# A change to a kernel

A Trainium2 kernel in raw Bass. Each change is traced through the code before it is run; then its result is given, and at the end why.

## The inputs

From the reference program:

~~~python
D_MODEL = 1024
BATCH = 1
SEQ = 256
DEPTH = 2
CTX_LEN = 256
GRID_W = 64
HEAD_DIM = 64
ROPE_THETA = 10000.0
QBLK = 128
EPS = 1e-6
A_HEADS = (D_MODEL // 2) // HEAD_DIM
A_KV_HEADS = A_HEADS // 4
A_WIDTH = A_HEADS * HEAD_DIM
B_WIDTH = D_MODEL - A_WIDTH
CONV_WIDTH = 31
AB_IN = A_WIDTH + 2 * A_KV_HEADS * HEAD_DIM + 2 * B_WIDTH
C_HEADS = (D_MODEL // 2) // HEAD_DIM
C_KV_HEADS = C_HEADS // 4
C_WIDTH = C_HEADS * HEAD_DIM
WINDOW = 128
D_WIDTH = D_MODEL - C_WIDTH
POOL_SIZES = (2, 4, 8, 16)
POOL_GROUP_WIDTH = D_WIDTH // len(POOL_SIZES)
CD_IN = C_WIDTH + 2 * C_KV_HEADS * HEAD_DIM + D_WIDTH
N_EXPERT_GROUPS = 4
EXPERTS_PER_GROUP = 8
N_EXPERTS = N_EXPERT_GROUPS * EXPERTS_PER_GROUP
TOP_K_INNER = 2
D_EXPERT = D_MODEL // 2
MOE_BLOCK = 128
NSA_HEADS = 8
NSA_KV_GROUPS = 1
NSA_HPG = NSA_HEADS // NSA_KV_GROUPS
SB_HEADS = 4
SB_HEAD_DIM = 128
ROPE_THETA_2 = 500000.0
ROT_DIM = HEAD_DIM // 4
CMP_BLOCK = 32
CMP_STRIDE = 16
CMP_HIDDEN = 256
SEL_BLOCK = 64
def setup_inputs(seed=0):
    out = dict(first_inputs(seed))
    for name, value in second_inputs(seed + 1).items():
        if name != "x":
            out[name + "_2"] = value
    return out
def setup_inputs(seed=0):
    import zlib
    import numpy as np
    out = dict(_drawn_inputs(seed))
    spreads = {}
    factors = {'ln1_g': 5.877,
     'q_norm_a': 8.0,
     'k_norm_a': 8.0,
     'conv_b': 13.86,
     'conv_ln_g': 18.039,
     'conv_ln_b': 18.31,
     'q_norm_c': 28.703,
     'k_norm_c': 26.235,
     'sink_c': 8.0,
     'pool_scale': 20.15,
     'rt_grp_b': 33.964,
     'rt_exp_b': 25.531,
     'ln2_g': 4.93,
     'norm_g_2': 2.929,
     'cmp_pe_2': 4.852}
    for name, (base, spread) in spreads.items():
        noise = np.random.default_rng([zlib.crc32(name.encode()), seed]).standard_normal(out[name].shape)
        drawn = base * np.exp(spread * noise) if base else spread * noise
        out[name] = jnp.asarray(drawn.astype(out[name].dtype))
    for name, factor in factors.items():
        out[name] = (out[name] * factor).astype(out[name].dtype)
    return out
~~~

## The kernel

This version passes the check below. Parts that the changes do not touch are left out, as marked.

~~~python
from contextlib import ExitStack
import concourse.bass as bass
from concourse import mybir
F32 = mybir.dt.float32
I32 = mybir.dt.int32
U32 = mybir.dt.uint32
ALU = mybir.AluOpType
ACT = mybir.ActivationFunctionType
AX_X = mybir.AxisListType.X
P = 128
D = 1024
KC = D // P
NX = 256
TG = 2
QT = NX // P
# ... lines 16 to 27 left out
NG, NE, DE = 4, 32, 512
EC = DE // P
RL = NG + NE
SLOTS = 64
# ... lines 32 to 40 left out
COL_SB = 512 + 6 * 64 + 24
COL_MG = COL_SB + 3 * 512
TWO_PI = 6.283185307179586
# ... lines 44 to 50 stand in the diff
          ("sink", HEADS), ("pool_scale", BC), ("rt_w", 2 * KC * RL), ("rt_b", 2 * RL)]
CONSTS = [("ident", P), ("headones", P), ("rot_a", P), ("swap", P), ("rot_b", P), ("dup0", P), ("dup1", P),
          ("tri_strict", P), ("negtri", P), ("trineg", P), ("band1", P), ("m01", P), ("iota", P),
          ("cos", NX), ("sin", NX), ("maskc", QT * NCMP), ("visc", QT * NCMP), ("invf", 1), ("eps", 1), ("fold", 2)]
LPARAMS = [("norm_g", 4 * KC), ("pe", 2 * (CB // 2)), ("w2", 2 * 2 * 64)]
# ... lines 56 to 61 left out
RING = 6
SLAB = 4096
def hybrid_program(nc, xT_in, params_in, consts_in, invcnt_in, lparams_in, pos_in, mod_w, w_in_ab, w_out_ab, w_in_cd,
                   w_out_cd, pool_w, ex_gate, ex_up, ex_down, w_in_2, cmp_w1, w_nsa_o, w_sb_o, w_out_2, w_ff1, w_ff2,
                   outT, y_rows):
    po, n_par = offsets(PARAMS)
    co, n_con = offsets(CONSTS)
    lo, n_lp = offsets(LPARAMS)
    ctx = ExitStack()
    with ctx:
        def sb(name, shape, dt=F32):
            return ctx.enter_context(nc.sbuf_tensor(name, shape, dt))
        def sem(name):
            return ctx.enter_context(nc.semaphore(name))
        ring = sb("ring", [P, RING, SLAB])
        xT = sb("xT", [P, TG, KC, NX])
        hT = sb("hT", [P, TG, KC, NX])
        cat = sb("cat", [P, 8, 512])
        sqb = sb("sqb", [P, 4, 512])
        E = sb("E", [P, 9216])
        par = sb("par", [P, n_par])
        con = sb("con", [P, n_con])
        lpar = sb("lpar", [P, n_lp])
        ones = sb("ones", [P, P])
        negones = sb("negones", [P, P])
        mneg = sb("mneg", [P, P])
        stdv = sb("stdv", [P, 512])
        modv = sb("modv", [P, 2, 48, 2])
        scale1 = sb("scale1", [P, 2, KC, 2])
        scale2 = sb("scale2", [P, 2, KC, 2])
        condv = sb("condv", [P, KC, 32])
        mrow = E[:, 6144:6656]
# ... lines 94 to 97 left out
        ps = ctx.enter_context(nc.psum_tensor("ps", [P, 8, 512], F32))
        def pc(name, a=0, n=None):
            at, w = po[name]
            return par[:, at + a:at + (w if n is None else a + n)]
        def cc(name):
            at, w = co[name]
            return con[:, at:at + w]
# ... lines 105 to 110 stand in the diff
        qk = e3(0, QKC, 512)
        kswap = E[:, 2560:3072]
        vtok = e3(3072, 4, P)
        GP = NX + 2 * HALO
        gpad = E[:, 3584:3584 + BC * TG * GP].rearrange("p (c g t) -> p c g t", c=BC, g=TG)
# ... lines 116 to 122 left out
        NTM = 4
# ... lines 124 to 133 left out
        lg = E[:, 8192:8336].rearrange("p (n r) -> p n r", n=NTM)
# ... lines 135 to 139 left out
        cum = e3(8496, 4, NE)
        M1 = e3(8624, 3, NTM * NE)
        gi8 = sb("gi8", [P, NTM, 8], U32)
        ei8 = sb("ei8", [P, NTM, 8], U32)
        slotf = sb("slotf", [P, NTM, 2])
        sloti = sb("sloti", [P, NTM * 2], I32)
# ... lines 146 to 162 left out
        trig = sb("trig", [P, 2, NX])
        cos2, sin2 = trig[:, 0, :], trig[:, 1, :]
# ... lines 165 to 179 left out
        cond_ready = sem("cond_ready")
        mod_mm = sem("mod_mm")
        mod_ev = sem("mod_ev")
        mod_fold = sem("mod_fold")
        mod_ready = sem("mod_ready")
        sq_ready = sem("sq_ready")
        ssq_mm = sem("ssq_mm")
        std_ready = sem("std_ready")
        rstd_ready = sem("rstd_ready")
        xn_ready = sem("xn_ready")
        h_ready = sem("h_ready")
# ... lines 191 to 222 left out
        out_mm = sem("out_mm")
        x_ready = sem("x_ready")
        dchain = sem("dve_chain")
# ... lines 226 to 235 left out
        for l in range(2):
# ... lines 237 to 239 left out
            moe[l]["w_in"] = [sem(f"w_in{r}_{l}") for r in range(RING)]
        stored_all = sem("stored_all")
        yg_in = [[sem(f"yg_in{l}{n}") for n in range(NTM if l == 0 else QT)] for l in range(2)]
# ... lines 243 to 245 left out
        mix_ready = sem("mix_ready")
        yt_mm = sem("yt_mm")
# ... lines 248 to 254 stand in the diff
        r2_ready = sem("r2_ready")
        cmp_mm = sem("cmp_mm")
# ... lines 257 to 271 left out
        wo_mm = sem("wo_mm")
# ... lines 273 to 276 left out
        xo_ready = sem("xo_ready")
# ... lines 278 to 282 left out
        spnop = sem("spnop")
# ... lines 284 to 288 left out
        MOD0 = 4
# ... lines 290 to 298 left out
        AB_IN, AB_OUT = MOD0, len(stream_a) - 2
        def mod_at(j):
            return j if j < MOD0 else j + 4
        NA, NB_ = len(stream_a), len(stream_b)
# ... lines 303 to 314 left out
        P2N, WON = 34, 16
# ... lines 316 to 339 left out
        def _(sp):
            sp.dma_start(con[:, :], consts_in).then_inc(inputs_in, 16)
            sp.dma_start(par[:, :], params_in).then_inc(inputs_in, 16)
            sp.dma_start(xT[:, :, :, :], xT_in).then_inc(inputs_in, 16)
            sp.dma_start(E[:, 0:NX].bitcast(I32), pos_in).then_inc(inputs_in, 16)
            def static_loads(stream, n0):
                for j, (src, shape, _used) in enumerate(stream):
                    n = n0 + j
                    if j >= RING:
                        s, v = stream[j - RING][2]
                        sp.wait_ge(s, v)
                    sp.dma_start(slab(n, shape), src).then_inc(slab_in[n % RING], 16)
                    if stream is stream_b and j == NB_ - 1:
                        sp.wait_ge(h_ready, 3 * KC)
                        sp.dma_start(invcnt, invcnt_in).then_inc(invcnt_ready, 16)
            def expert_stream(l, before):
                sems = moe[l]
                sp.wait_ge(plan_ready, l + 1)
                pairs = sp.value_load(blki[0:1, MAXB:MAXB + 1], min_val=1, max_val=MAXB // 2)
                for s, v in before:
                    sp.wait_ge(s, v)
                with sp.Fori(0, pairs) as i:
# ... lines 362 to 365 left out
                    for w in range(3):
                        if w < 2:
                            sp.wait_ge(sems["gu_mm"], 2 * i + w + 1)
                        else:
                            sp.wait_ge(sems["y_mm"], i + 1)
                        sp.sem_inc(spnop, 1)
                        for u in range(2):
                            src, shape = loads[u][w]
                            sp.dma_start(slab(2 * w + u, shape), src).then_inc(sems["w_in"][2 * w + u], 16)
                sp.wait_ge(sems["gu_mm"], 2 * pairs + 2)
                sp.sem_inc(spnop, 1)
                sp.wait_ge(sems["y_mm"], pairs + 1)
# ... lines 378 to 385 stand in the diff
                    if j < RING:
                        last = USED2 - 1 - (USED2 - 1 - j) % RING
                        sp.wait_ge(wo_mm, i * WON + KC + last - J_F2 + 1)
                    else:
                        s, per, v = slabs[j - RING][2]
# ... lines 391 to 402 stand in the diff
            return row.rearrange("p (g t) -> p g t", g=TG)
        def src_of(full, k):
            return xT[:, :, k, :] if full else xT[:, 0, k, :]
        def hsrc(full, k):
            return hT[:, :, k, :] if full else hT[:, 0, k, :]
# ... lines 408 to 414 left out
        def _(act):
            chain = [0]
            def link(ins):
                chain[0] += 1
# ... lines 419 to 441 stand in the diff
                act.activation(dst, src, func, **kw).then_inc(proj_ev, 1)
            def qsq(g, c, w):
# ... lines 444 to 446 left out
                act.activation(sqb[:, g % 2, 0:w], qk[:, c, 0:w], ACT.Square).then_inc(qsq_ready, 1)
            def qstd(g, w):
# ... lines 449 to 451 left out
                act.activation(sqb[:, 2 + g % 2, 0:w], ps[:, 5, 0:w], ACT.Sqrt, bias=eps, scale=1.0 / DH).then_inc(qstd_ready, 1)
# ... lines 453 to 458 left out
            def attend_pt(n, u, nblk):
                act.wait_ge(tr_mm, n + 1)
                act.activation(probT[:, u, 0:nblk, :], ps[:, 2 + u, 0:nblk * P].rearrange("p (b q) -> p b q", b=nblk),
                               ACT.Copy).then_inc(pt_ready, 1)
            proj_n = {"qk": {}}
# ... lines 464 to 479 stand in the diff
                    evac(base + c, qk[:, c, 0:wc], ps[:, c % 4, 0:wc])
                    proj_n["qk"][g0 + c] = base + c + 1
# ... lines 482 to 498 left out
                act.wait_ge(swap_mm, layer + 1)
                act.activation(kswap, ps[:, 6, :], ACT.Copy).then_inc(swap_ev, 1)
                units = attention_units(layer)
                for s in range(len(units) + 1):
                    if s < len(units):
# ... lines 504 to 509 left out
                        else:
                            attend_exp(n, u, [((0, 512), 0)], SC_A)
                            if layer == 1:
                                act.activation(es[:, u, :], pc("sink", h, 1), ACT.Exp, bias=nb[:, u, 0:1]).then_inc(sink_ready, 1)
                    if full and 1 <= s <= 24 - MOD0:
                        act.wait_ge(mod_mm, MOD0 + s)
                        act.activation(mrow, ps[:, 6, :], ACT.Copy).then_inc(mod_ev, 1)
# ... lines 517 to 524 left out
                if full:
                    act.wait_ge(cd_ready, 1)
                    for c in range(BC):
                        act.activation(sqb[:, c, :], cat[:, 4 + c, :], ACT.Square).then_inc(csq_ready, 1)
                    act.wait_ge(cvar_mm, 1)
                    act.activation(stdv[:, :], ps[:, 5, :], ACT.Sqrt, bias=eps, scale=1.0 / 512).then_inc(cstd_ready, 1)
                    for c in range(BC):
# ... lines 532 to 539 stand in the diff
                if h % 2 == 1 and last:
                    act.wait_ge(pv_mm, n + 1)
                    w = 512 if layer == 0 else NX
                    act.activation(cat[:, h // 2, 0:w], ps[:, 4 + (h // 2) % 2, 0:w], ACT.Copy).then_inc(o_ready, 1)
            def experts(l):
                nt = NTM if l == 0 else QT
                sems = moe[l]
                for q in range(2 * nt):
                    act.wait_ge(ht_mm, (0, 2 * NTM)[l] + q + 1)
                    act.activation(htok[:, q // 2, (q % 2) * 512:(q % 2) * 512 + 512], ps[:, 4 + q % 3, :], ACT.Copy).then_inc(ht_ev, 1)
# ... lines 550 to 555 left out
                act.sem_inc(sems["y_ready"], 1)
                act.sem_inc(sems["y_stored"], 16)
                def gathered(count):
                    act.wait_ge(sems["xg_mm"], count)
                    act.activation(xg, ps[:, 0:2, :].rearrange("p b (k s) -> p (b k) s", s=PAIR), ACT.Copy).then_inc(sems["xg_ready"], 1)
                gathered(1)
                with act.Fori(0, pairs) as i:
# ... lines 563 to 567 left out
                    act.activation(yb, ps[:, 6:8, :].rearrange("p a b -> p (a b)"), ACT.Copy).then_inc(sems["y_ready"], 1)
                    act.wait_ge(sems["y_ready"], i + 2)
                    act.dma_start(y_rows[bass.ds(i * PAIR, PAIR), :], yb).then_inc(sems["y_stored"], 16)
                act.wait_ge(sems["y_stored"], 16 * pairs + 16)
                act.sem_inc(stored_all, 1)
            block1(0)
            experts(0)
            block1(1)
# ... lines 576 to 585 stand in the diff
                for n in range(4):
                    ev2(n, qp[:, n, :], ps[:, n % 4, 0:NX]).then_inc(p2_ev, 1)
                for n in range(4, 7):
                    ev2(n, kv[:, n - 4, :], ps[:, n % 4, 0:NX]).then_inc(p2_ev, 1)
                ev2(7, vsw, ps[:, 3, 0:NX].rearrange("p (n d) -> p n d", n=QT))
                ev2(7, gates[:, :, :], ps[:, 3, NX:NX + 48].rearrange("p (n d) -> p n d", n=QT), ACT.Sigmoid).then_inc(p2_ev, 1)
                for n in range(8, 12):
                    ev2(n, sbq[:, n - 8, :], ps[:, n % 4, 0:NX], scale=SC_B).then_inc(p2_ev, 1)
# ... lines 594 to 600 left out
                act.activation(hcmp[:, :, :], ps[:, 6, 0:64].rearrange("p (v c) -> p v c", v=4), ACT.Copy).then_inc(cmp_ready, 1)
# ... lines 602 to 606 left out
                act.activation(scmp, scmp, ACT.Exp, scale=SC_A).then_inc(pce_ready, 1)
                act.wait_ge(pct_mm, i + 1)
                act.activation(pcT, ps[:, 4, :].rearrange("p (b q) -> p b q", b=4), ACT.Copy).then_inc(pct_ready, 1)
# ... lines 610 to 613 left out
                act.activation(spl, spl, ACT.Exp, scale=-1.0).then_inc(sb_act, 1)
                act.wait_ge(sb_act, 5 * i + 2)
                act.activation(spl, spl, ACT.Ln, bias=1.0).then_inc(sb_act, 1)
# ... lines 617 to 619 left out
                act.activation(osb, ps[:, 0:SBH, 0:NX], ACT.Copy).then_inc(sb_act, 1)
                for s in range(2 * HEADS + 2):
# ... lines 622 to 629 left out
                    if s >= 2 and (s - 2) % 4 == 3:
                        n, c = 40 + 16 * i + s - 2, (s - 2) // 4
                        act.wait_ge(pv_mm, n + 1)
                        act.activation(onsa[:, c, :], ps[:, 4 + c % 2, 0:NX], ACT.Copy).then_inc(o_ready, 1)
                def out_norm(c):
                    for m in range(KC):
                        act.wait_ge(wo_mm, WON + WON * i + KC * c + m + 1)
                        if m >= 4:
                            act.wait_ge(nss_mm, WON * i + KC * c + m - 3)
                        act.activation(yres[:, m, :], ps[:, m % 4, 0:NX], ACT.Copy)
                        act.activation(sqb[:, m % 4, 0:NX], ps[:, m % 4, 0:NX], ACT.Square).then_inc(nsq_ready, 1)
# ... lines 641 to 648 stand in the diff
                        act.wait_ge(ffh_ready, 32 * i + m - 3)
                    act.activation(sqb[:, m % 4, 0:NX], ps[:, m % 4, 0:NX], ACT.Relu).then_inc(f1_ev, 1)
# ... lines 651 to 654 left out
        def _(pe):
            def take_slab(n, shape):
                pe.wait_ge(slab_in[n % RING], 16 * (n // RING + 1))
                return slab(n, shape)
            def mm_chunk(out, w, m0, rhs, nk=KC, start=True, stop=True):
# ... lines 660 to 670 stand in the diff
                    pe.wait_ge(mod_ev, j)
                for k in range(KC):
                    q = k % 4
                    ins = pe.matmul(ps[32 * q:32 * q + 32, 6, :], condv[:, k, :], w[:, k, :], start=k < 4, stop=k >= 4)
                ins.then_inc(mod_mm, 1)
            def mod_columns(j):
                pe.wait_ge(mod_ev, j + 1)
                bank, at = (5, 8 * j) if j < MOD0 else (7, 8 * (j - MOD0))
                for m in range(4):
                    ins = pe.matmul(ps[:, bank, at + 2 * m:at + 2 * m + 2], mrow[:, m * P:m * P + P], cc("fold"), start=True, stop=True)
                ins.then_inc(mod_fold, 1)
            def qss(g, c, w):
# ... lines 683 to 685 left out
                pe.matmul(ps[:, 5, 0:w], cc("headones"), sqb[:, g % 2, 0:w], start=True, stop=True).then_inc(qss_mm, 1)
# ... lines 687 to 691 left out
            def block1(layer):
                full = layer == 0
# ... lines 694 to 699 stand in the diff
                        pe.wait_ge(proj_ev, base + n - 3)
                w = take_slab(n0, (KC, 512))
                wq = 512 if full else NX
                for c in range(QC):
                    mm_chunk(ps[:, c, 0:wq], w, c * P, lambda k: hsrc(full, k)).then_inc(proj_mm, 1)
                w = take_slab(n0 + 1, (KC, 512))
                bank_free(4)
                mm_chunk(ps[:, 0, :], w, 0, lambda k: hsrc(True, k)).then_inc(proj_mm, 1)
# ... lines 708 to 713 left out
                for n in range(8):
# ... lines 715 to 717 left out
                    if full or n < BC:
                        bank_free(6 + n)
                        mm_chunk(ps[:, (6 + n) % 4, 0:wq], w, (m % 4) * P, lambda k: hsrc(full, k)).then_inc(proj_mm, 1)
                    if n < QKC:
                        qss(g0 + n, n, 512 if n == QC else wq)
                    if 1 <= n <= QKC:
                        qrot(g0 + n - 1, n - 1)
                pe.wait_ge(rope_ready, g0 + QKC)
# ... lines 726 to 731 stand in the diff
                        n, h, kind = units[s]
                        if s >= 2:
# ... lines 734 to 755 left out
                    if s >= 2:
# ... lines 757 to 760 left out
                        if ch >= 2 and h % 2 == 0 and kind == 0:
                            pe.wait_ge(o_ready, 4 * layer + ch - 1)
# ... lines 763 to 773 left out
                if full:
                    mod_columns(23)
                    pe.wait_ge(conv_ready, 1)
                    for c in range(BC):
# ... lines 778 to 787 stand in the diff
                    pe.wait_ge(pool_ready, BC)
                    for g in range(BC):
                        ins = pe.matmul(ps[:, 6 + g // 2, (g % 2) * NX:(g % 2) * NX + NX], wp[:, g, :], pt_pool[:, g, :], start=True, stop=True)
# ... lines 791 to 804 stand in the diff
                    pe.wait_ge(pt_ready, n - 1)
                for b, (c0, c1) in enumerate(blocks):
                    ins = pe.transpose(ps[:, 2 + u, b * P:b * P + P], prob[:, u, c0:c1], ident)
                ins.then_inc(tr_mm, 1)
            def experts(l):
                nt = NTM if l == 0 else QT
                sems = moe[l]
                pe.wait_ge(h_ready, KC * (2 * l + 2))
# ... lines 813 to 820 left out
                for q in range(2 * nt):
                    if q >= 3:
                        pe.wait_ge(ht_ev, (0, 2 * NTM)[l] + q - 2)
# ... lines 824 to 835 left out
                pe.wait_ge(ht_ev, (2 * NTM, 2 * NTM + 2 * QT)[l])
                pairs = pe.value_load(blki[0:1, MAXB:MAXB + 1], min_val=1, max_val=MAXB // 2)
                pe.sem_inc(sems["gu_mm"], 2)
                pe.sem_inc(sems["y_mm"], 1)
# ... lines 840 to 873 left out
                for n in range(nt):
                    t = (0, NTM)[l] + n
                    pe.wait_ge(mix_ready, t + 1)
                    if n >= 2:
                        pe.wait_ge(x2_ready, t - 1)
# ... lines 879 to 890 stand in the diff
            experts(1)
            def layer2(i):
                call = 4 + 2 * i
                def take(j, shape):
                    pe.wait_ge(slab_in[j % RING], slab2_count(i, j))
# ... lines 896 to 898 left out
                pe.wait_ge(h_ready, KC * call + KC)
# ... lines 900 to 903 left out
                def chunks(n, j, count, width=512):
                    w = take(j, (KC, width))
                    for c in range(count):
                        bank_free(n + c)
                        mm_chunk(ps[:, (n + c) % 4, 0:NX], w, c * P, hn).then_inc(p2_mm, 1)
# ... lines 909 to 1017 left out
                for m in range(KC):
# ... lines 1019 to 1021 left out
                    mm_chunk(ps[:, m % 4, NX:512], ws, m * P, lambda k: osb[:, k, :], 4).then_inc(y2_mm, 1)
                def out_norm(c, chunk):
                    for m in range(KC + 1):
                        if m < KC:
                            if m >= 4:
                                pe.wait_ge(nsq_ready, WON * i + KC * c + m - 3)
                            chunk(m).then_inc(wo_mm, 1)
                        if m >= 1:
                            pe.wait_ge(nsq_ready, WON * i + KC * c + m)
                            pe.matmul(ps[:, 7, 0:NX], ones[:, :], sqb[:, (m - 1) % 4, 0:NX], start=m == 1, stop=m == KC).then_inc(nss_mm, 1)
# ... lines 1032 to 1035 left out
                pe.wait_ge(h_ready, KC * call + 2 * KC)
                for j in range(8):
                    w = take(J_F1 + j, (KC, 512))
                    for c in range(4):
                        m = 4 * j + c
                        if m >= 4:
                            pe.wait_ge(f1_ev, 32 * i + m - 3)
                        mm_chunk(ps[:, m % 4, 0:NX], w, c * P, hn).then_inc(f1_mm, 1)
                pe.wait_ge(ffh_ready, 32 * i + 32)
# ... lines 1045 to 1051 stand in the diff
        def _(dve):
            chain = [0]
            def link(ins):
                chain[0] += 1
                ins.then_inc(dchain, 1)
                dve.wait_ge(dchain, chain[0])
            def step(ins, back):
                chain[0] += 1
                ins.then_inc(dchain, 1)
# ... lines 1061 to 1073 stand in the diff
            dve.memset(negones[:, :], -1.0)
            dve.memset(pcp[:, :, :, :], 0.0)
            dve.memset(vblk[:, :, :], 0.0)
            dve.wait_ge(inputs_in, 16 * n_in)
            dve.tensor_scalar(mneg[:, :], cc("m01"), 1.0, -NEG, ALU.subtract, ALU.mult).then_inc(setup_done, 1)
            ang, kf = sqb[:, 0, 0:NX], sqb[:, 1, 0:NX]
            link(dve.tensor_copy(ang, E[:, 0:NX].bitcast(I32)))
            link(dve.tensor_scalar(ang, ang, cc("invf"), None, ALU.mult))
            link(dve.tensor_scalar(kf, ang, 1.0 / TWO_PI, None, ALU.mult))
            link(dve.tensor_scalar(kf, kf, MAGIC, None, ALU.add))
            link(dve.tensor_scalar(kf, kf, MAGIC, None, ALU.subtract))
            for part in (C1, C2, C3):
                link(dve.scalar_tensor_tensor(ang, kf, -part, ang, ALU.mult, ALU.add))
            link(dve.tensor_scalar(cos2, ang, TWO_PI / 4, None, ALU.add))
            link(dve.tensor_scalar(kf, cos2, TWO_PI / 2, -TWO_PI, ALU.is_gt, ALU.mult))
            link(dve.tensor_tensor(cos2, cos2, kf, ALU.add))
            link(dve.tensor_scalar(cos2, cos2, 3.1415925, -3.1415925, ALU.min, ALU.max))
            dve.tensor_scalar(sin2, ang, 3.1415925, -3.1415925, ALU.min, ALU.max).then_inc(trig_ready, 1)
            def mod_bias(l, m0, m1, bank, at):
                n = m1 - m0
                bias = pc("mod_b", 48 * l + m0, n).unsqueeze(2).broadcast_to([P, n, 2])
                return dve.tensor_tensor(modv[:, l, m0:m1, :], ps[:, bank, at:at + 2 * n].rearrange("p (m c) -> p m c", c=2), bias, ALU.add)
            def mod_scale(dst, l, at, gain):
# ... lines 1097 to 1105 stand in the diff
            def modulation_rest():
                dve.wait_ge(mod_fold, 24)
                mod_bias(0, 4 * MOD0, 48, 7, 0)
                link(mod_bias(1, 0, 48, 7, 2 * (48 - 4 * MOD0)))
                mod_scale(scale2, 0, 32, "ln2_g")
                mod_scale(scale1, 1, 8, "ln1_g")
                mod_scale(scale2, 1, 32, "ln2_g").then_inc(mod_ready, 1)
            def qk_norm(g, c, w, gain):
# ... lines 1114 to 1116 left out
                dve.scalar_tensor_tensor(qk[:, c, 0:w], qk[:, c, 0:w], gain, r[:, 0:w], ALU.mult, ALU.mult).then_inc(qn_ready, 1)
# ... lines 1118 to 1121 left out
                dve.tensor_tensor(qk[:, c, 0:NX], qk[:, c, 0:NX], r[:, 0:NX], ALU.add).then_inc(rope_ready, 1)
# ... lines 1123 to 1133 left out
            def unit_max(n, u, views, sc):
                dve.wait_ge(sc_mm, n + 1)
                w = views.shape[1]
                return dve.tensor_reduce(mx[:, u, 0:w], views, AX_X, ALU.max), w
            def block1(layer):
                full = layer == 0
# ... lines 1140 to 1145 stand in the diff
                    qk_norm(g0 + c, c, 512 if c == QC else w, pc(("qn_a", "qn_c")[layer] if c < QC else ("kn_a", "kn_c")[layer]))
                taps = iter(())
# ... lines 1148 to 1184 left out
                if full:
# ... lines 1186 to 1189 left out
                    dve.sem_inc(conv_ready, 1)
# ... lines 1191 to 1196 left out
                    for c in range(BC):
                        dve.tensor_tensor(cat[:, 4 + c, :], cat[:, 4 + c, :], stdv[:, :], ALU.mult).then_inc(cn_ready, 1)
# ... lines 1199 to 1203 left out
                for m in range(KC):
                    dve.wait_ge(out_mm, KC * layer + m + 1)
# ... lines 1206 to 1208 left out
                    ins.then_inc(x_ready, 1)
                norm(2 * layer + 1, full)
            def pool_windows(base):
                dve.wait_ge(invcnt_ready, 16)
                for c in range(BC):
# ... lines 1214 to 1225 left out
                    dve.tensor_tensor(pt_pool[:, c, :], pt_pool[:, c, :], upad[:, c, PPAD:PPAD + NX], ALU.subtract).then_inc(pool_ready, 1)
            def experts(l):
# ... lines 1228 to 1247 left out
                dve.tensor_tensor(rsc[:, 2, 0:nt], em8[:, 0:nt, 1], em8[:, 0:nt, 0], ALU.subtract).then_inc(gmax_ready, 1)
# ... lines 1249 to 1251 left out
                dve.tensor_tensor(M1[:, 2, 0:nt * NE], M1[:, 0, 0:nt * NE], M1[:, 1, 0:nt * NE], ALU.add).then_inc(m_ready, 1)
# ... lines 1253 to 1258 left out
                link(dve.tensor_scalar(cum[:, 0, :], cnt, 0.0, None, ALU.is_gt))
                for q in range(1, nt * P // SLOTS):
                    link(dve.scalar_tensor_tensor(cum[:, 0, :], cnt, float(SLOTS * q), cum[:, 0, :], ALU.is_gt, ALU.add))
                cur = cum[:, 0, :]
                for q in range(5):
                    nxt, s = cum[:, 1 + q % 2, :], 1 << q
# ... lines 1265 to 1278 stand in the diff
                link(dve.tensor_reduce(blkf[0:1, 0:MAXB], blk_cmp, AX_X, ALU.add))
                link(dve.tensor_scalar(blkf[0:1, 0:MAXB], blkf[0:1, 0:MAXB], float(NE - 1), None, ALU.min))
                link(dve.tensor_scalar(blkf[0:1, MAXB:MAXB + 1], cur[0:1, NE - 1:NE], 0.5, None, ALU.mult))
                link(dve.tensor_scalar(blk_cmp[:, 0, 0:MAXB // 2], iota[0:1, 0:MAXB // 2], blkf[0:1, MAXB:MAXB + 1], None, ALU.is_lt))
                link(dve.tensor_reduce(blkf[0:1, MAXB + 1:MAXB + 2], blk_cmp[:, 0, 0:MAXB // 2], AX_X, ALU.add))
                link(dve.tensor_copy(blki[0:1, MAXB:MAXB + 1], blkf[0:1, MAXB + 1:MAXB + 2]))
# ... lines 1285 to 1290 stand in the diff
                    for n in range(nt):
                        dve.tensor_scalar(sel[:, n, :], iota, slotf[:, n, 0:1], None, ALU.is_equal).then_inc(sems["moe_chain"], 1)
                    dve.wait_ge(sems["moe_chain"], count + nt)
                    for n in range(nt):
                        dve.scalar_tensor_tensor(sel[:, n, :], iota, slotf[:, n, 1:2], sel[:, n, :], ALU.is_equal, ALU.add).then_inc(
                            sems["moe_chain"], 1)
                    dve.wait_ge(sems["moe_chain"], count + 2 * nt)
                    dve.tensor_scalar(slotf[:, 0:nt, :], slotf[:, 0:nt, :], float(PAIR), None, ALU.subtract).then_inc(sems["sel_ready"], 1)
# ... lines 1299 to 1310 left out
                dve.sem_inc(sel_over, 1)
                for n in range(nt + 1):
                    if n < nt:
                        dve.wait_ge(yg_in[l][n], 32)
                        link(dve.tensor_scalar(yg[:, n, 0, :], yg[:, n, 0, :], wts[:, n, 0:1], None, ALU.mult))
                        dve.scalar_tensor_tensor(yg[:, n, 0, :], yg[:, n, 1, :], wts[:, n, 1:2], yg[:, n, 0, :], ALU.mult, ALU.add).then_inc(mix_ready, 1)
                    if n >= 1:
                        m, t = n - 1, (0, NTM)[l] + n - 1
                        dve.wait_ge(yt_mm, t + 1)
                        for k in range(KC):
                            x = xT[:, m // 2, k, (m % 2) * P:(m % 2) * P + P]
# ... lines 1322 to 1334 stand in the diff
                def link2(ins):
# ... lines 1336 to 1342 stand in the diff
                    src, dst = (qp[:, c, :], qr[:, c, :]) if c < 4 else (kv[:, c - 3, :], kv[:, c - 3, :])
                    dve.tensor_tensor(t, ps[:, 4 + c // 2, (c % 2) * NX:(c % 2) * NX + NX], sin2, ALU.mult)
                    link2(dve.tensor_tensor(dst, src, cos2, ALU.mult))
                    dve.tensor_tensor(dst, dst, t, ALU.add).then_inc(r2_ready, 1)
# ... lines 1347 to 1372 left out
                dve.tensor_tensor(rows_c, rows_c, cst[:, 0, :].unsqueeze(2).broadcast_to([P, QT * HEADS, NCMP]), ALU.subtract).then_inc(pcn_ready, 1)
# ... lines 1374 to 1394 left out
                dve.tensor_tensor(zs, zs, ps[:, 4:8, 0:384], ALU.add).then_inc(sb_dve, 1)
# ... lines 1396 to 1411 left out
                for m in range(KC):
                    dve.wait_ge(y2_mm, KC * i + m + 1)
                    dve.tensor_tensor(mg[:, m, :], mg[:, m, :], ps[:, m % 4, 0:NX], ALU.mult)
                    link2(dve.tensor_tensor(mg[:, KC + m, :], mg[:, KC + m, :], ps[:, m % 4, NX:512], ALU.mult))
                    dve.tensor_tensor(mixT[:, m, :], mg[:, m, :], mg[:, KC + m, :], ALU.add).then_inc(mix2_ready, 1)
                def out_norm(c):
                    dve.wait_ge(nstd_ready, 2 * i + c + 1)
                    link2(dve.reciprocal(stdv[:, 0:NX], stdv[:, 0:NX]))
                    for k in range(KC):
# ... lines 1421 to 1427 stand in the diff
                    dve.tensor_tensor(ffh[:, m, :], r, r, ALU.mult).then_inc(ffh_ready, 1)
                out_norm(1)
                assert chain2[0] == LINKS2, chain2[0]
# ... lines 1431 to 1433 left out
        def _(pool):
# ... lines 1435 to 1438 left out
            with pool.Fori(pairs, MAXB // 2 + 1) as i:
                pool.dma_start(y_rows[bass.ds(i * PAIR, PAIR), :], zrows).then_inc(tail_stored, 16)
            tail = pool.value_load(blki[0:1, MAXB + 1:MAXB + 2], min_val=1, max_val=MAXB // 2)
            pool.wait_ge(tail_stored, 16 * tail)
            pool.sem_inc(zrows_ready, 1)
            for l in range(2):
                pool.wait_ge(stored_all, l + 1)
                pool.wait_ge(sel_over, l + 1)
                for n in range(NTM if l == 0 else QT):
                    for k in range(2):
                        pool.indirect_dma_start(out=yg[:, n, k, :], out_offset=None, in_=y_rows,
                                                in_offset=bass.IndirectOffsetOnAxis(ap=sloti[:, 2 * n + k:2 * n + k + 1], axis=0)).then_inc(yg_in[l][n], 16)
def constants():
# ... lines 1452 to 1481 left out
    ang = np.concatenate([(tok // 64).astype(np.float32)[:, None] * inv, (tok % 64).astype(np.float32)[:, None] * inv], axis=1)
# ... lines 1483 to 1499 left out
def kernel(**inputs):
# ... lines 1501 to 1511 left out
    rt_w = np.concatenate([a["rt_grp_w"], a["rt_exp_w"]], axis=2)
# ... lines 1513 to 1523 left out
    layer = {
# ... lines 1525 to 1546 left out
~~~

## The check

Each version is built for the chip and then run in the instruction-level simulator with its race detector on. The run must end, and the outputs must be finite and agree with the reference within bounds. A version can fail by a data race, a semaphore race, a deadlock, NaN or inf, wrong values, a read of memory that it has not written, or a refusal by the build. The simulator fills memory that was never written with NaN and refuses most reads of bytes that still belong to an earlier tile.

## Change 1, to the kernel above

~~~diff
--- before.py
+++ after.py
@@ -44,7 +44,7 @@
 C1 = 6.28125
 C2 = 0.0019350051879882812
 C3 = TWO_PI - C1 - C2
-LINKS2 = 90
+LINKS2 = 91
 MAGIC = 12582912.0
 PARAMS = [("cond", 2 * KC), ("mod_b", 2 * 48), ("ln1_g", 2 * KC), ("ln2_g", 2 * KC), ("qn_a", 1), ("kn_a", 1),
           ("conv_w", BC * TAPS), ("conv_b", BC), ("cln_g", BC), ("cln_b", BC), ("qn_c", 1), ("kn_c", 1),
@@ -105,6 +105,8 @@
         def lp(name, a, n):
             at, w = lo[name]
             return lpar[:, at + a:at + a + n]
+        lpars = par[:, po["rt_w"][0]:po["rt_w"][0] + 2 * n_lp]
+        assert po["rt_w"][0] + 2 * n_lp <= n_par
         ident = cc("ident")
         def e3(at, a, b):
             return E[:, at:at + a * b].rearrange("p (a b) -> p a b", a=a)
@@ -248,7 +250,7 @@
         x2_ready = sem("x2_ready")
         trig_done = sem("trig_done")
         trig_ready = sem("trig_ready")
-        lpar_in = sem("lpar_in")
+        lpars_in = sem("lpars_in")
         p2_mm = sem("p2_mm")
         p2_ev = sem("p2_ev")
         r2_mm = sem("r2_mm")
@@ -378,8 +380,11 @@
                 sp.sem_inc(spnop, 1)
             static_loads(stream_a, 0)
             expert_stream(0, [stream_a[NA - RING + r][2] for r in range(RING)])
+            sp.wait_ge(yg_in[0][NTM - 1], 32)
             static_loads(stream_b, NA)
             expert_stream(1, [stream_b[NB_ - RING + r][2] for r in range(RING)])
+            sp.wait_ge(yg_in[1][QT - 1], 32)
+            sp.dma_start(lpars.rearrange("p (a n) -> p a n", a=2), lparams_in.rearrange("a p n -> p a n")).then_inc(lpars_in, 16)
             with sp.Fori(0, 2) as i:
                 slabs = layer_slabs(i)
                 for j, (src, shape, _used) in enumerate(slabs):
@@ -391,12 +396,7 @@
                         sp.wait_ge(s, i * per + v)
                     sp.sem_inc(spnop, 1)
                     sp.dma_start(slab(j, shape), src).then_inc(slab_in[j % RING], 16)
-                    if j == RING - 1:
-                        sp.wait_ge(x2_ready, 6)
-                        sp.wait_ge(xo_ready, i * 2 * KC + 1)
-                        sp.sem_inc(spnop, 1)
-                        sp.dma_start(lpar[:, :], lparams_in[bass.ds(i, 1), :, :].rearrange("a p n -> p (a n)")).then_inc(lpar_in, 16)
-            sp.wait_ge(xo_ready, 2 * 2 * KC + 1)
+            sp.wait_ge(xo_ready, 2 * 2 * KC + KC)
             sp.dma_start(outT, xT[:, 0, :, :]).then_inc(out_stored, 16)
             sp.wait_ge(out_stored, 16)
         def g2(row):
@@ -419,23 +419,22 @@
                 ins.then_inc(achain, 1)
                 act.wait_ge(achain, chain[0])
             eps = cc("eps")
-            def norm(call, full, scale, shift):
+            def norm_stats(call, full, ready):
                 if not (isinstance(call, int) and call == 0):
                     act.wait_ge(h_ready, call * KC)
                 for k in range(KC):
+                    ready(k)
                     if k >= 4:
                         act.wait_ge(ssq_mm, call * KC + k - 3)
                     act.activation(sq_of(full, k), src_of(full, k), ACT.Square).then_inc(sq_ready, 1)
                 act.wait_ge(ssq_mm, call * KC + KC)
                 w = 512 if full else NX
                 act.activation(stdv[:, 0:w], ps[:, 7, 0:w], ACT.Sqrt, bias=eps, scale=1.0 / D).then_inc(std_ready, 1)
+            def modulate(call, full, scale, shift):
                 for k in range(KC):
                     act.wait_ge(xn_ready, call * KC + k + 1)
                     for g in range(TG if full else 1):
-                        kw = dict(scale=scale(k, g))
-                        if shift is not None:
-                            kw["bias"] = shift(k, g)
-                        ins = act.activation(hT[:, g, k, :], hT[:, g, k, :], ACT.Identity, **kw)
+                        ins = act.activation(hT[:, g, k, :], hT[:, g, k, :], ACT.Identity, scale=scale(k, g), bias=shift(k, g))
                     ins.then_inc(h_ready, 1)
             def evac(n, dst, src, func=ACT.Copy, **kw):
                 act.wait_ge(proj_mm, n + 1)
@@ -464,16 +463,24 @@
             act.wait_ge(inputs_in, 16 * n_in)
             act.wait_ge(setup_done, 1)
             act.activation(condv[:, :, 0:2], pc("cond").rearrange("p (k c) -> p k c", c=2), ACT.Silu).then_inc(cond_ready, 1)
-            act.wait_ge(trig_ready, 1)
-            act.activation(sin2, sin2, ACT.Sin)
-            act.activation(cos2, cos2, ACT.Sin).then_inc(trig_done, 1)
+            def trig():
+                act.wait_ge(trig_ready, 1)
+                act.activation(sin2, sin2, ACT.Sin)
+                act.activation(cos2, cos2, ACT.Sin).then_inc(trig_done, 1)
             def block1(layer):
                 base, g0 = (0, 0) if layer == 0 else (14, 5)
                 full = layer == 0
-                act.wait_ge(mod_ready, layer + 1)
-                if layer:
+                if full:
+                    norm_stats(0, True, lambda k: None)
+                    for j in range(MOD0):
+                        act.wait_ge(mod_mm, j + 1)
+                        act.activation(mrow, ps[:, 6, :], ACT.Copy).then_inc(mod_ev, 1)
+                    trig()
+                    act.wait_ge(mod_ready, 1)
+                else:
                     act.wait_ge(x2_ready, NTM)
-                norm(2 * layer, True, lambda k, g: scale1[:, layer, k, g:g + 1], lambda k, g: modv[:, layer, k, g:g + 1])
+                    norm_stats(2, True, lambda k: None)
+                modulate(2 * layer, True, lambda k, g: scale1[:, layer, k, g:g + 1], lambda k, g: modv[:, layer, k, g:g + 1])
                 w = 512 if full else NX
                 for c in range(QKC):
                     wc = 512 if c == QC else w
@@ -532,8 +539,9 @@
                         act.wait_ge(cn_ready, c + 1)
                         act.activation(cat[:, 4 + c, :], cat[:, 4 + c, :], ACT.Silu, scale=pc("cln_g", c, 1),
                                        bias=pc("cln_b", c, 1)).then_inc(bx_ready, 1)
-                act.wait_ge(x_ready, KC * (layer + 1))
-                norm(2 * layer + 1, full, lambda k, g: scale2[:, layer, k, g:g + 1], lambda k, g: modv[:, layer, 24 + k, g:g + 1])
+                norm_stats(2 * layer + 1, full, lambda k: act.wait_ge(x_ready, KC * layer + k + 1))
+                act.wait_ge(mod_ready, 2)
+                modulate(2 * layer + 1, full, lambda k, g: scale2[:, layer, k, g:g + 1], lambda k, g: modv[:, layer, 24 + k, g:g + 1])
             def head_out(unit, layer):
                 n, h, kind = unit
                 last = kind == 2 if layer == 0 else kind == 1
@@ -576,10 +584,8 @@
             experts(1)
             def layer2(i):
                 call = 4 + 2 * i
-                act.wait_ge(lpar_in, 16 * i + 16)
                 act.wait_ge(x2_ready, 6)
-                act.wait_ge(xo_ready, 2 * KC * i + 1)
-                norm(call, False, lambda k, g: lp("norm_g", k, 1), None)
+                norm_stats(call, False, lambda k: act.wait_ge(xo_ready, 2 * KC * i + k + 1))
                 def ev2(n, dst, src, func=ACT.Copy, **kw):
                     act.wait_ge(p2_mm, P2N * i + n + 1)
                     return act.activation(dst, src, func, **kw)
@@ -641,8 +647,7 @@
                     act.wait_ge(nss_mm, WON * i + KC * c + KC)
                     act.activation(stdv[:, 0:NX], ps[:, 7, 0:NX], ACT.Sqrt, bias=eps, scale=1.0 / D).then_inc(nstd_ready, 1)
                 out_norm(0)
-                act.wait_ge(xo_ready, 2 * KC * i + 1 + KC)
-                norm(call + 1, False, lambda k, g: lp("norm_g", 2 * KC + k, 1), None)
+                norm_stats(call + 1, False, lambda k: act.wait_ge(xo_ready, 2 * KC * i + KC + k + 1))
                 for m in range(FF // P):
                     act.wait_ge(f1_mm, 32 * i + m + 1)
                     if m >= 4:
@@ -660,11 +665,13 @@
                 for k in range(nk):
                     ins = pe.matmul(out, w[:, k, m0:m0 + P], rhs(k), start=start and k == 0, stop=stop and k == nk - 1)
                 return ins
+            def square_sum(call, full, k):
+                w = 512 if full else NX
+                pe.wait_ge(sq_ready, KC * call + k + 1)
+                pe.matmul(ps[:, 7, 0:w], ones[:, :], sqb[:, k % 4, 0:w], start=k == 0, stop=k == KC - 1).then_inc(ssq_mm, 1)
             def norm(call, full):
-                w = 512 if full else NX
                 for k in range(KC):
-                    pe.wait_ge(sq_ready, KC * call + k + 1)
-                    pe.matmul(ps[:, 7, 0:w], ones[:, :], sqb[:, k % 4, 0:w], start=k == 0, stop=k == KC - 1).then_inc(ssq_mm, 1)
+                    square_sum(call, full, k)
             def mod_sum(j):
                 w = take_slab(mod_at(j), (KC, 512))
                 if j:
@@ -694,6 +701,11 @@
                 base, g0 = (0, 0) if full else (14, 5)
                 n0 = AB_IN if full else NA
                 norm(2 * layer, True)
+                if full:
+                    pe.wait_ge(cond_ready, 1)
+                    for j in range(MOD0):
+                        mod_sum(j)
+                        mod_columns(j)
                 pe.wait_ge(h_ready, KC * (2 * layer + 1))
                 def bank_free(n):
                     if n >= 4:
@@ -726,6 +738,11 @@
                 pe.matmul(ps[:, 6, :], cc("swap"), qk[:, QC, :], start=True, stop=True).then_inc(swap_mm, 1)
                 pe.wait_ge(swap_ev, layer + 1)
                 pe.wait_ge(proj_ev, base + (14 if full else 10))
+                ow = AB_OUT if full else NA + 4
+                def heads_first(m0, m1):
+                    w = take_slab(ow, (KC, 512))
+                    for m in range(m0, m1):
+                        mm_chunk(ps[:, m, 0:wq], w, m * P, lambda k: cat[:, k, 0:wq], 4, stop=False)
                 units = attention_units(layer)
                 for s in range(len(units) + 2):
                     if s < len(units):
@@ -778,10 +795,12 @@
                         ins = pe.matmul(ps[:, 6, :], ones[:, :], cat[:, 4 + c, :], start=c == 0, stop=c == BC - 1)
                     ins.then_inc(cmu_mm, 1)
                     pe.wait_ge(o_ready, 4)
+                    heads_first(0, 2)
                     for c in range(BC):
                         pe.wait_ge(csq_ready, c + 1)
                         ins = pe.matmul(ps[:, 5, :], ones[:, :], sqb[:, c, :], start=c == 0, stop=c == BC - 1)
                     ins.then_inc(cvar_mm, 1)
+                    heads_first(2, 4)
                     pe.wait_ge(bx_ready, BC)
                 else:
                     wp = take_slab(n0 + 3, (BC, P))
@@ -791,14 +810,18 @@
                     ins.then_inc(pool_mm, 1)
                     pe.wait_ge(px_ready, 1)
                 pe.wait_ge(o_ready, 4 * layer + 4)
-                ow = AB_OUT if full else NA + 4
                 for m in range(KC):
                     if m % 4 == 0:
                         w = take_slab(ow + m // 4, (KC, 512))
                     if m >= 4:
                         pe.wait_ge(x_ready, KC * layer + m - 3)
-                    mm_chunk(ps[:, m % 4, 0:wq], w, (m % 4) * P, lambda k: cat[:, k, 0:wq]).then_inc(out_mm, 1)
-                norm(2 * layer + 1, full)
+                    for k in range(4 if full and m < 4 else 0, KC):
+                        ins = pe.matmul(ps[:, m % 4, 0:wq], w[:, k, (m % 4) * P:(m % 4) * P + P], cat[:, k, 0:wq], start=k == 0, stop=k == KC - 1)
+                    ins.then_inc(out_mm, 1)
+                    if m >= 2:
+                        square_sum(2 * layer + 1, full, m - 2)
+                for k in (6, 7):
+                    square_sum(2 * layer + 1, full, k)
             def transposes(n, u, blocks, again):
                 pe.wait_ge(pn_ready, n + 1)
                 if again:
@@ -879,12 +902,9 @@
                     for k in range(KC):
                         ins = pe.transpose(ps[:, 2 * (n % 2) + k // 4, (k % 4) * P:(k % 4 + 1) * P], yg[:, n, 0, k * P:(k + 1) * P], ident)
                     ins.then_inc(yt_mm, 1)
+            pe.sem_inc(wo_mm, WON)
             pe.wait_ge(inputs_in, 16 * n_in)
             pe.wait_ge(setup_done, 2)
-            pe.wait_ge(cond_ready, 1)
-            for j in range(MOD0):
-                mod_sum(j)
-                mod_columns(j)
             block1(0)
             experts(0)
             block1(1)
@@ -1045,7 +1065,6 @@
                 out_norm(1, lambda m: mm_chunk(ps[:, m % 4, 0:NX], take(J_F2 + m, (32, P)), 0, lambda k: ffh[:, k, :], 32))
             pe.wait_ge(trig_done, 1)
             pe.wait_ge(x2_ready, 6)
-            pe.sem_inc(wo_mm, WON)
             with pe.Fori(0, 2) as i:
                 layer2(i)
         @block.vector
@@ -1061,13 +1080,16 @@
                 if chain[0] > back:
                     dve.wait_ge(dchain, chain[0] - back)
             iota = cc("iota")
-            def norm(call, full):
+            def norm(call, full, gain=None):
                 w = 512 if full else NX
                 dve.wait_ge(std_ready, call + 1)
                 dve.reciprocal(stdv[:, 0:w], stdv[:, 0:w]).then_inc(rstd_ready, 1)
                 dve.wait_ge(rstd_ready, call + 1)
                 for k in range(KC):
-                    dve.tensor_tensor(hsrc(full, k), src_of(full, k), g2(stdv[:, :]) if full else stdv[:, 0:NX], ALU.mult).then_inc(xn_ready, 1)
+                    if gain is None:
+                        dve.tensor_tensor(hsrc(full, k), src_of(full, k), g2(stdv[:, :]) if full else stdv[:, 0:NX], ALU.mult).then_inc(xn_ready, 1)
+                    else:
+                        dve.scalar_tensor_tensor(hT[:, 0, k, :], xT[:, 0, k, :], gain(k), stdv[:, 0:NX], ALU.mult, ALU.mult).then_inc(h_ready, 1)
             dve.memset(condv[:, :, :], 0.0)
             dve.memset(gpad, 0.0).then_inc(setup_done, 1)
             dve.memset(ones[:, :], 1.0)
@@ -1097,9 +1119,6 @@
                 g = pc(gain, KC * l, KC).unsqueeze(2).broadcast_to([P, KC, 2])
                 return dve.scalar_tensor_tensor(dst[:, l, :, :], modv[:, l, at:at + KC, :], 1.0, g, ALU.add, ALU.mult)
             def modulation_first():
-                for j in range(MOD0):
-                    dve.wait_ge(mod_mm, j + 1)
-                    dve.tensor_copy(mrow, ps[:, 6, :]).then_inc(mod_ev, 1)
                 dve.wait_ge(mod_fold, MOD0)
                 link(mod_bias(0, 0, 4 * MOD0, 5, 0))
                 mod_scale(scale1, 0, 8, "ln1_g").then_inc(mod_ready, 1)
@@ -1140,6 +1159,8 @@
                 base, g0 = (0, 0) if full else (14, 5)
                 w = 512 if full else NX
                 norm(2 * layer, True)
+                if full:
+                    modulation_first()
                 if not full:
                     dve.memset(upad, 0.0).then_inc(setup_done, 1)
                 for c in range(QKC):
@@ -1265,14 +1286,6 @@
                     link(dve.tensor_copy(nxt[:, 0:s], cur[:, 0:s]))
                     link(dve.tensor_tensor(nxt[:, s:NE], cur[:, s:NE], cur[:, 0:NE - s], ALU.add))
                     cur = nxt
-                link(dve.tensor_tensor(cum[:, 3, :], cur, cum[:, 0, :], ALU.subtract))
-                for n in range(nt):
-                    link(dve.scalar_tensor_tensor(lg[:, n, 0:NE], cum[:, 3, :], float(SLOTS), ps[:, 1, n * NE:(n + 1) * NE], ALU.mult, ALU.add))
-                for k in range(2):
-                    mk = M1[:, k, 0:nt * NE].rearrange("p (n e) -> p n e", n=nt)
-                    link(dve.tensor_tensor(mk, mk, lg[:, 0:nt, 0:NE], ALU.mult))
-                    link(dve.tensor_reduce(slotf[:, 0:nt, k], mk, AX_X, ALU.add))
-                link(dve.tensor_copy(sloti[:, 0:2 * nt].rearrange("p (n k) -> p n k", k=2), slotf[:, 0:nt, :]))
                 ends = cur[0:1, :].unsqueeze(1).broadcast_to([1, MAXB, NE])
                 blocks = iota[0:1, 0:MAXB].unsqueeze(2).broadcast_to([1, MAXB, NE])
                 link(dve.tensor_tensor(blk_cmp, ends, blocks, ALU.is_le))
@@ -1285,6 +1298,14 @@
                 link(dve.tensor_scalar(blkf[0:1, MAXB + 1:MAXB + 2], blkf[0:1, MAXB + 1:MAXB + 2], -1.0, float(MAXB // 2 + 1), ALU.mult, ALU.add))
                 link(dve.tensor_copy(blki[0:1, MAXB + 1:MAXB + 2], blkf[0:1, MAXB + 1:MAXB + 2]))
                 dve.tensor_copy(blki[0:1, 0:MAXB], blkf[0:1, 0:MAXB]).then_inc(plan_ready, 1)
+                link(dve.tensor_tensor(cum[:, 3, :], cur, cum[:, 0, :], ALU.subtract))
+                for n in range(nt):
+                    link(dve.scalar_tensor_tensor(lg[:, n, 0:NE], cum[:, 3, :], float(SLOTS), ps[:, 1, n * NE:(n + 1) * NE], ALU.mult, ALU.add))
+                for k in range(2):
+                    mk = M1[:, k, 0:nt * NE].rearrange("p (n e) -> p n e", n=nt)
+                    link(dve.tensor_tensor(mk, mk, lg[:, 0:nt, 0:NE], ALU.mult))
+                    link(dve.tensor_reduce(slotf[:, 0:nt, k], mk, AX_X, ALU.add))
+                link(dve.tensor_copy(sloti[:, 0:2 * nt].rearrange("p (n k) -> p n k", k=2), slotf[:, 0:nt, :]))
                 dve.wait_ge(plan_ready, l + 1)
                 pairs = dve.value_load(blki[0:1, MAXB:MAXB + 1], min_val=1, max_val=MAXB // 2)
                 def build(count):
@@ -1322,13 +1343,12 @@
                             ins = dve.scalar_tensor_tensor(x, ps[:, 2 * (m % 2) + k // 4, (k % 4) * P:(k % 4 + 1) * P], modv[:, l, 40 + k, m // 2:m // 2 + 1], x,
                                                            ALU.mult, ALU.add)
                         ins.then_inc(x2_ready, 1)
-            modulation_first()
             block1(0)
             experts(0)
             block1(1)
             experts(1)
             dve.wait_ge(x2_ready, 6)
-            dve.sem_inc(xo_ready, 1)
+            dve.sem_inc(xo_ready, KC)
             def layer2(i):
                 call = 4 + 2 * i
                 chain2 = [0]
@@ -1336,7 +1356,9 @@
                     chain2[0] += 1
                     ins.then_inc(d2chain, 1)
                     dve.wait_ge(d2chain, LINKS2 * i + chain2[0])
-                norm(call, False)
+                dve.wait_ge(lpars_in, 16)
+                link2(dve.tensor_copy(lpar[:, :], lpars[:, bass.ds(i * n_lp, n_lp)]))
+                norm(call, False, lambda k: lp("norm_g", k, 1))
                 for c in range(6):
                     dve.wait_ge(r2_mm, 10 * i + c // 2 * 2 + 2)
                     t = sqb[:, 3, (c % 2) * NX:(c % 2) * NX + NX]
@@ -1421,7 +1443,7 @@
                         link2(dve.scalar_tensor_tensor(yres[:, k, :], yres[:, k, :], lp("norm_g", (2 * c + 1) * KC + k, 1), stdv[:, 0:NX], ALU.mult, ALU.mult))
                         dve.tensor_tensor(xT[:, 0, k, :], xT[:, 0, k, :], yres[:, k, :], ALU.add).then_inc(xo_ready, 1)
                 out_norm(0)
-                norm(call + 1, False)
+                norm(call + 1, False, lambda k: lp("norm_g", 2 * KC + k, 1))
                 for m in range(FF // P):
                     dve.wait_ge(f1_ev, 32 * i + m + 1)
                     r = sqb[:, m % 4, 0:NX]
~~~

### Trace

1. Hunks in order.
- LINKS2 goes from 90 to 91.
- `lpars` aliases `par` from rt_w on, with an assert.
- Semaphore lpar_in becomes lpars_in.
- SP: waits on yg_in before stream_b and before one lparams DMA; the per-layer DMA is gone; the last wait is xo_ready 40.
- ACT: `norm` splits into `norm_stats` and `modulate`. The trig block becomes a function called later. `norm_stats(0)` and four mod_sum evacuations (mrow, bank 6) enter block1(0). Later norms wait per chunk on x_ready or xo_ready.
- PE: `square_sum`; mod sums after norm(0); `heads_first` on banks 0-3; square sums interleaved with the output projection; `sem_inc(wo_mm, WON)` at the start.
- DVE: `norm` takes a gain and increments h_ready. modulation_first moves behind norm(0). Slot computation moves behind plan_ready. xo_ready starts at KC. lpar is copied from lpars.

2. Lengths of `lpars`. rt_w is 2*8*36 = 576 columns and rt_b is 72, the last entries: 648. n_lp = 32 + 32 + 256 = 320, doubled 640. The assert holds (640 <= 648). The DMA overwrites router weights and biases. Could a router still read them? SP waits `yg_in[1][QT - 1]` >= 32. Those gathers follow `stored_all` and `sel_over` of layer 1, which come after the routing that fed the experts. The overwrite is ordered behind its readers. DVE waits `lpars_in` 16 before the copy, and the copy is linked; one more link matches 91.

3. xo_ready. It starts at 8; each layer adds 16. ACT call 4+2i waits 16i+k+1: at i=0, 1..8 are met by the initial 8; at i=1, 17..24 need all of layer 0, whose end value is 24. The second norm waits 16i+8+k+1, which needs chunk k of out_norm(0). SP's final 40 is 8+32. The counts agree.

4. h_ready has two incrementing engines. ACT makes 4*8 = 32 in calls 0-3, then DVE makes calls 4-7. DVE's first gain norm waits for std_ready 5, which ACT issues after its earlier modulates; PE waits 40 for call 4. No mixed order can meet that wait.

5. wo_mm now gets 16 at PE start. Can SP load layer-2 slabs too early? For i=0 its waits for the first RING slabs are at most 8 + 8 = 16, so they no longer hold it. The new wait on yg_in[1] precedes them, and gathers need every y block stored, so the expert matmuls have read the ring. That closes for the ring slots.

6. Out projection. At m=2 PE waits sq_ready for chunk 0, ACT waits x_ready KC*layer+1, and DVE makes that from out_mm 1, issued at m=0. At m=7 chunk 5 is needed; x_ready 6 follows out_mm 6. ACT at k=4 waits ssq_mm for chunk 0, already issued. There is no cycle. Bank 7 holds columns for modulation_rest; where DVE calls that is left out, but the x update's gate must come from its output, and x_ready precedes every new write to bank 7.

7. `heads_first(0, 2)` writes banks 0 and 1 after `o_ready` 4, when all attention reads feeding those heads are done; banks 2 and 3 likewise. The later loop starts at k=4 with start False, continuing the group, and m >= 4 opens its group with k=0. Slab ow is the same one, waited at the same count.

8. Slot computation after plan_ready. It reads bank 1, lg, M1 and cum. `cur` after five passes is cum[:,1], and cum[:,0] is not written in between. blk_cmp's address is left out, so an overlap with lg or M1 cannot be judged. Expert gathers need `sel`, which DVE builds afterwards. sloti is linked before sel_over, which Pool waits for.

9. Startup on ACT. The old order was: wait inputs_in, wait setup_done 1, Silu, `act.wait_ge(trig_ready, 1)`, two Sin, then norm. The removed position of that wait also gated the first norm. The new order is: inputs_in, setup_done 1, Silu, then block1(0), `norm_stats(0, True, lambda k: None)`. In it call == 0 skips the h_ready wait, ready(0) does nothing, and k < 4 skips ssq_mm. So the first four `act.activation(sq_of(full, k), src_of(full, k), ACT.Square)` run with no further wait. trig_ready is waited only in `trig()`, after norm_stats and the four mod evacuations.

10. Which bytes does sq_of name? Its definition is left out, but PE's reader is `sqb[:, k % 4, 0:w]` with w = 512, behind sq_ready KC*call+k+1. The square must therefore lie at sqb[:, 0, 0:512] for k=0 and sqb[:, 1, 0:512] for k=1.

11. Who else uses these? DVE: `ang, kf = sqb[:, 0, 0:NX], sqb[:, 1, 0:NX]`. After inputs_in it writes mneg (setup_done reaches 2), copies pos into ang and then runs a linked chain of twelve more steps through ang, kf, cos2 and sin2. The final `dve.tensor_scalar(sin2, ang, ...)` reads ang and only then increments trig_ready.
Is anything in that chain ordered with ACT's squares? ACT's setup_done 1 is met by the gpad memset, before the chain. cond_ready goes to PE, not DVE. The chain waits only on dchain. PE waits setup_done 2, which is raised before ang is written, and DVE never waits on sq_ready before block1. ACT's write of slot 0 and DVE's writes and reads of sqb[:, 0, 0:256] stand in no order; slot 1 is the same with kf. The Trainium skill says engines run independently, synchronize only through semaphores, and treat unsynced access to the same memory as a hazard.

12. Would timing hide it? Both sides start at inputs_in. ACT has one small Silu ahead of the square; DVE has over a dozen dependent operations. They overlap in time too: the angle would be mixed with squares of x, or PE would sum angles into the variance.

13. Rest of the startup. mrow at E[6144:6656] lies clear of gpad (3584 to 5872) and of pos. PE's mod_sum(j) waits mod_ev j, now from ACT; mod_columns writes bank 5, read by DVE after mod_fold 4. ACT waits mod_ready 1 only after those evacuations, so there is no cycle.

14. Weighing: the one fault met is the unordered use of sqb slots 0 and 1 between DVE's angle reduction and ACT's first squares, present on every schedule and at the very start. Wrong values would only be its consequence. The unseen blk_cmp address is a lesser doubt. The forecast is that the race detector stops this version with a data race on sqb.

Verdict before the run: it fails with a data race (chance of passing: 4 in 100).

### Result

The version failed with a data race.

~~~text
RaceCondition: Single-core race (core 0)
WRITE(sqb) without proper synchronization with prior op WRITE(sqb) which is DVE instruction #8, but this WRITE is only synchronized with DVE instructions through #2.
Prior Instruction I-5798 : DVE TensorCopy out=[dt.float32@sqb_set:[[2048, 128], [1, 256]]] in=[dt.int32@E_set:[[9216, 128], [1, 256]]]  update:S[dve_chain]++1
Current Instruction I-585 : ACT Activation out=[dt.float32@sqb_set:[[2048, 128], [1, 512]]] in=[dt.float32@xT_set:[[4096, 128], [2048, 2], [1, 256]], 0, 1, 0] func=ActivationFunctionType.Square  update:S[sq_ready]++1
~~~

## Trying a fix

Step 11 of the trace found this fault: I-5798 is DVE's TensorCopy of pos into ang, sqb slot 0, and I-585 is ACT's 512-wide Square in the same slot. ACT is synchronized only through DVE instruction #2. Slot 1 holds kf likewise, so both scratch views have to leave sqb.

~~~diff
--- before.py
+++ after.py
@@ -1099,5 +1099,5 @@
             dve.wait_ge(inputs_in, 16 * n_in)
             dve.tensor_scalar(mneg[:, :], cc("m01"), 1.0, -NEG, ALU.subtract, ALU.mult).then_inc(setup_done, 1)
-            ang, kf = sqb[:, 0, 0:NX], sqb[:, 1, 0:NX]
+            ang, kf = kswap[:, 0:NX], kswap[:, NX:2 * NX]
             link(dve.tensor_copy(ang, E[:, 0:NX].bitcast(I32)))
             link(dve.tensor_scalar(ang, ang, cc("invf"), None, ALU.mult))
~~~

The angle chain moves to E[2560:3072], clear of pos, gpad and mrow. ACT first writes kswap after swap_mm, which follows rope_ready from DVE and so the whole chain; the squares then have sqb to themselves. The deferred trig() stays as the change placed it. No count or space total moves. The risks are a left-out view likely sharing E early, and a second fault hidden behind this one, such as blk_cmp meeting lg or M1. Chance of passing: 80 in 100.

The patched version passed the check.

The run confirms that the race on `sqb` is gone; the patched version was not run on a chip. The patch cures the fault and gives up nothing: no wait is added and `trig()` stays late. "have to leave sqb" is too strong, since `act.wait_ge(trig_ready, 1)` ahead of `norm_stats(0, ...)` would also order the pairs. The new range ends at 3072 and `gpad` starts at 3584, so the two are clear of each other whatever HALO is. Other early views of `E` are in left-out lines, and for those only the passing run speaks.

## Why change 1 failed

Before the change, `act.wait_ge(trig_ready, 1)` stood ahead of the first norm, and the last sine step raises that semaphore after the linked chain. That wait was enough to protect both borrowed slots. `act.wait_ge(mod_ready, layer + 1)` also stood ahead of the first norm, and `modulation_first()` raised `mod_ready` after the angle chain. The change moved both waits behind the squares, and `modulation_first()` behind DVE's first norm. The deciding rule, a semaphore-only order between independent engines, is the Trainium skill's (Trainium Architecture — The Big Picture), which calls unsynced access to the same memory a real hazard. A chip could mix angles with squares; not run.

The trace in hindsight. The forecast was right. Steps 9 to 11 decided it: the removed position of `trig_ready`, then the shared slots. Three details are loose or wrong. The old order in step 9 leaves out the wait for `mod_ready` 1 between the two Sin and the norm. Step 1 says that later norms wait per chunk on `x_ready` or `xo_ready`; call 2 waits once for `x2_ready` and its `ready` does nothing. Of the "twelve more steps" in step 11, eleven are linked and the last raises `trig_ready`. Recounted: 576 + 72 = 648 against 640; xo_ready 8, 24, 40; h_ready 32, then 40. Step 10 inferred `sq_of` from its reader; the message confirms slot 0. The slot 1 pair with `kf` is likely, not named. Steps 2, 5 and 13 used left-out CB, USED2 and HALO, step 6 the unseen call of `modulation_rest`. The doubt of step 8 about `blk_cmp` did not show in the check: the patched version keeps that order and passed.

To carry over. When a semaphore wait is removed or moved later on an engine, or work is moved ahead of it, list every access it used to precede, including scratch that borrows another buffer, and find what still orders each pair.
